# A change to a kernel

A Trainium2 kernel in Tile. Each change is traced through the code before it is run; then its result is given, and at the end why.

## The inputs

From the reference program:

~~~python
D_MODEL = 2048
BATCH = 1
SEQ = 512
DEPTH = 1
DEC_BATCH = 8
DEC_SEQ = 1
PAST_LEN = 2048
PAGE_SIZE = 128
N_HEADS = 8
N_KV_HEADS = 2
HEAD_DIM = 128
Q_PER_KV = N_HEADS // N_KV_HEADS
ATTN_WIDTH = N_HEADS * HEAD_DIM
KV_WIDTH = N_KV_HEADS * HEAD_DIM
IDX_HEADS = 16
IDX_DIM = 128
TOPK_MAX = 256
Q_BLOCK = 128
GMLP_WIDTH = 1024
GMLP_GROUPS = 8
GMLP_GROUP_DIM = GMLP_WIDTH // GMLP_GROUPS
CHUNK = 128
RMS_EPS = 1e-6
LN_EPS = 1e-5
SPLIT_SIZES = (ATTN_WIDTH, KV_WIDTH, KV_WIDTH, IDX_HEADS * IDX_DIM, IDX_HEADS, IDX_DIM, ATTN_WIDTH,
               GMLP_WIDTH, GMLP_WIDTH, GMLP_WIDTH, D_MODEL, D_MODEL)
IN_WIDTH = sum(SPLIT_SIZES)
kernel_name = "dsa_gmlp_gated_hybrid_step"
_first_inputs = setup_inputs
_narrow_inputs = setup_inputs
~~~

The reference program's inputs, by name, type and shape:

~~~text
x_prompt: float32 [1, 512, 2048]
x_sample: float32 [8, 1, 2048]
cache_k: float32 [1, 160, 128, 2, 128]
cache_v: float32 [1, 160, 128, 2, 128]
cache_k_idx: float32 [1, 160, 128, 128]
page_table: int32 [8, 16]
norm_in_g: float32 [1, 2048]
w_in: float32 [1, 2048, 11920]
w_proj_a: float32 [1, 1024, 2048]
w_proj_b: float32 [1, 1024, 2048]
w_out: float32 [1, 2048, 2048]
ln_g: float32 [1, 1024]
ln_b: float32 [1, 1024]
w_spatial: float32 [1, 8, 128, 128]
b_spatial: float32 [1, 8, 128]
norm_f_g: float32 [2048]
~~~

## The kernel

This version passes the check below. Parts that the changes do not touch are left out, as marked.

~~~python
from concourse import mybir
import concourse.bass as bass
import concourse.tile as tile
from concourse.masks import make_identity
from concourse._compat import with_exitstack
F32 = mybir.dt.float32
F32R = mybir.dt.float32r
I32 = mybir.dt.int32
U32 = mybir.dt.uint32
AF = mybir.ActivationFunctionType
ALU = mybir.AluOpType
AX = mybir.AxisListType
P = 128
D = 2048
NS = 8
S = 512
T = NS + S
HALF = T // 2
KT = D // P
NB = S // P
HD = 128
NIH = 16
GW = 1024
PAST = 2048
NPAGE = 16
TOPS = 256
TOPP = 128
C_Q, C_K, C_V, C_QI, C_WI, C_KI = 0, 1024, 1280, 1536, 3584, 3600
C_ZA, C_U, C_VB, C_ZB, C_GA, C_GB = 3728, 4752, 5776, 6800, 7824, 9872
SCALE = HD ** -0.5
WSCALE = (NIH ** -0.5) * (HD ** -0.5)
NEG = -1.0e30
GONE = -3.0e38
SLOTS = 37
LOOK = 2
GA_AHEAD = 4
NQI = T - P
DVE_SHARE = 0.9
DVE_MOST = 6000.0
def pos(c):
    return (c - 1) % NB
def off(c):
    return NS + P * pos(c)
@with_exitstack
def kernel_body(
    ctx, tc, x_prompt, x_sample, cache_k, cache_v, cache_k_idx, page_table, norm_in_g, w_in,
    w_proj_a, w_proj_b, w_out, ln_g, ln_b, w_spatial, b_spatial, norm_f_g,
    y_prompt, y_sample, new_k_p, new_v_p, new_ki_p, new_k_s, new_v_s, new_ki_s, new_gv_s,
):
    nc = tc.nc
    V = {"dve": 0.0, "credit": 0.0}
    class Counted:
        def __getattr__(self, name):
            f = getattr(nc.vector, name)
            def g(out, *a, **k):
# ... lines 56 to 58 left out
                if name in ("match_replace", "max_index"):
                    n = a[0].shape[-1] if name == "match_replace" else a[1].shape[-1]
                    n = max(n, out.shape[-1])
                elif name in ("max", "bn_stats", "tensor_reduce"):
                    src = k.get("in_", a[0] if a else None)
                    n = 1
                    for d in src.shape[1:]:
                        n *= d
                V["dve"] += 66 + n * (0.6 if name in ("tensor_scalar", "tensor_copy") else 1.042)
                return f(out, *a, **k)
            return g
    vec = Counted()
    const = ctx.enter_context(tc.tile_pool(name="const", bufs=1))
    hpool = ctx.enter_context(tc.tile_pool(name="hpool", bufs=1))
    wraw = ctx.enter_context(tc.tile_pool(name="wraw", bufs=3))
    wspl = ctx.enter_context(tc.tile_pool(name="wspl", bufs=LOOK + 1))
    pools = {}
    dram = ctx.enter_context(tc.tile_pool(name="scratch", bufs=1, space=bass.MemoryType.DRAM))
    psm = ctx.enter_context(tc.tile_pool(name="psm", bufs=2, space=bass.MemoryType.PSUM))
    pss = ctx.enter_context(tc.tile_pool(name="pss", bufs=4, space=bass.MemoryType.PSUM))
    ctx.enter_context(tc.manual_schedule())
    xp = x_prompt[0]
    xs = x_sample.rearrange("b o d -> (b o) d")
    yp = y_prompt[0]
    ys = y_sample.rearrange("b o d -> (b o) d")
    w_in2 = w_in[0]
    def TT(name, shape=(P, T), dt=F32):
        return pools["t"].tile(list(shape), dt, tag="t", name=name)
    def SB(name, shape=(P, 512)):
        return pss.tile(list(shape), F32, tag="s", name=name)
    def f32(ap):
        return ap.bitcast(F32)
    def mm3(out, ah, al, bh, bl, start, stop):
        nc.tensor.matmul(out, lhsT=ah, rhs=bh, start=start, stop=False)
        nc.tensor.matmul(out, lhsT=ah, rhs=bl, start=False, stop=False)
        nc.tensor.matmul(out, lhsT=al, rhs=bh, start=False, stop=stop)
    def sub(out, a, b):
        vec.tensor_tensor(out, a, b, op=ALU.subtract)
    def add(out, a, b):
        vec.tensor_tensor(out, a, b, op=ALU.add)
    def mul(out, a, b):
        vec.tensor_tensor(out, a, b, op=ALU.mult)
    def hilo(hi, lo, src):
        nc.scalar.activation(hi, src, AF.Copy)
        sub(lo, src, f32(hi))
    def halves(t):
        return t.rearrange("p (a n) -> p a n", a=2)
    ident = const.tile([P, P], F32, name="ident")
    make_identity(nc, ident)
    cbias = const.tile([P, P], F32, name="cbias")
    nc.gpsimd.memset(cbias, 0.0)
    nc.gpsimd.affine_select(out=cbias, in_=cbias, compare_op=ALU.is_ge, fill=NEG, base=0,
                            pattern=[[-1, P]], channel_multiplier=1)
    gT = const.tile([P, KT], F32, name="gT")
    newt = const.tile([P, 16], F32, name="newt")
    def rsqrt(r, v):
        n, w = v.shape
        nc.scalar.activation(r, v, AF.Sqrt)
        vec.reciprocal(r, r)
        t = newt[:n, :w]
        if w == 1:
            vec.scalar_tensor_tensor(t, r, v, r, op0=ALU.mult, op1=ALU.mult)
        else:
            mul(t, r, r)
            mul(t, t, v)
        vec.tensor_scalar(t, t, -0.5, 1.5, op0=ALU.mult, op1=ALU.add)
        mul(r, r, t)
    groups = []
    def group(ap, col, nk, rhs, evacs, cuts=((0, HALF), (HALF, T))):
        groups.append((ap, col, nk, rhs, evacs, cuts))
    hT_hi = hpool.tile([P, KT, T], F32R, name="hT_hi")
    hT_lo = hpool.tile([P, KT, T], F32R, name="hT_lo")
    def rhs_h(k):
        return hT_hi[:, k, :], hT_lo[:, k, :]
    raws = []
    chunks = []
    raw_tiles = {}
    spl_tiles = {}
    state = {"raw": 0, "ps": None}
    def build():
        for ap, col, nk, rhs, evacs, cuts in groups:
            r0 = len(raws)
            for kc in range(nk // 8):
                raws.append((ap, col, kc))
            for u in range(2):
                for kc in range(nk // 8):
                    chunks.append(dict(raw=r0 + kc, u=u, kc=kc, first=kc == 0, last=kc == nk // 8 - 1,
                                       free=u == 1, rhs=rhs, evac=evacs[u], cuts=cuts))
    def load_raw(halved=False):
        r = state["raw"]
        if r >= len(raws):
            return
        ap, col, kc = raws[r]
        t = wraw.tile([P, 8, 256], F32, name="raw")
        src = ap[kc * 1024:(kc + 1) * 1024, col:col + 256].rearrange("(k p) c -> p k c", p=P)
        for c0, c1 in ((0, P), (P, 2 * P)) if halved else ((0, 2 * P),):
            nc.sync.dma_start(t[:, :, c0:c1], src[:, :, c0:c1])
        raw_tiles[r] = t
        state["raw"] = r + 1
    def split(i):
        if i >= len(chunks):
            return
        ch = chunks[i]
        src = raw_tiles[ch["raw"]][:, :, ch["u"] * P:(ch["u"] + 1) * P]
        hi = wspl.tile([P, 8, P], F32R, name="whi")
        lo = wspl.tile([P, 8, P], F32R, name="wlo")
        for k in range(0, 8, 2 if i == 0 else 8):
            e = k + (2 if i == 0 else 8)
            hilo(hi[:, k:e], lo[:, k:e], src[:, k:e])
        spl_tiles[i] = (hi, lo)
        if ch["free"]:
            del raw_tiles[ch["raw"]]
            load_raw()
    def main_chunk(i, hook=None):
        ch = chunks[i]
        if ch["first"]:
            state["ps"] = psm.tile([P, 2, 512], F32, name="pm")
        ps = state["ps"]
        hi, lo = spl_tiles.pop(i)
        for k in range(8):
            kt = ch["kc"] * 8 + k
            if hook is not None:
                hook(kt)
            rh, rl = ch["rhs"](kt)
            for j, (w, a) in enumerate(((hi, rh), (hi, rl), (lo, rh))):
                for h, (t0, t1) in enumerate(ch["cuts"]):
                    nc.tensor.matmul(ps[:, h, :t1 - t0], lhsT=w[:, k, :], rhs=a[:, t0:t1],
                                     start=(ch["first"] and k == 0 and j == 0),
                                     stop=(ch["last"] and k == 7 and j == 2))
        return ps
    jobs, back = [], []
    def start(gen):
        jobs.append(gen)
    qsi = const.tile([P, NS, NIH], F32, name="qsi")
    qs = const.tile([P, NS, 8], F32, name="qs")
    zs = const.tile([P, 8, NS], F32, name="zs")
    wrow = const.tile([P, NB, NIH], F32, name="wrow")
    wrow_s = const.tile([NS, NIH], F32, name="wrow_s")
    kiTs = const.tile([P, NS], F32, name="kiTs")
    row = const.tile([NS, PAST + 1], F32, name="row")
    idxu = const.tile([NS, TOPS], U32, name="idxu")
    ridx = const.tile([P, 2, NS], I32, name="ridx")
    newm = const.tile([P, 2, NS], I32, name="newm")
    pt8 = const.tile([NS, NPAGE], I32, name="pt8")
    kidx_ix = const.tile([P, NS, 4], I32, name="kidx_ix")
    wsd = dram.tile([1, NS * NIH], F32, name="wsd")
    srd = dram.tile([NS, PAST], F32, name="srd")
    kd = dram.tile([NS, 256], F32, name="kd")
    vd = dram.tile([NS, 256], F32, name="vd")
    mixd = dram.tile([KT, P, T], F32, name="mixd")
    evacs_of = {}
    ob, oa = {}, {}
    def lz(name, *a):
        return lambda ps: evacs_of[name](*a)(ps)
    for j in range(0, 16, 2):
        group(w_in2, C_QI + j * P, KT, rhs_h, [lz("evac_qi", j), lz("evac_qi", j + 1)], ((0, NQI),))
    for kind, col in (("k", C_K), ("v", C_V)):
        group(w_in2, col, KT, rhs_h, [lz("evac_kv", kind, 0), lz("evac_kv", kind, 1)])
    for j in range(0, 8, 2):
        group(w_in2, C_VB + j * P, KT, rhs_h, [lz("evac_vb", j), lz("evac_vb", j + 1)])
    for j4 in (0, 4):
        for j in (j4, j4 + 2):
            group(w_in2, C_U + j * P, KT, rhs_h, [lz("evac_u", j), lz("evac_u", j + 1)])
        for j in (j4, j4 + 2):
            group(w_in2, C_ZB + j * P, KT, rhs_h, [lz("evac_zb", j), lz("evac_zb", j + 1)])
    for j in range(0, 16, 2):
        group(w_in2, C_GB + j * P, KT, rhs_h, [lz("evac_g", ("b", j)), lz("evac_g", ("b", j + 1))])
        group(w_proj_b[0], j * P, 8, lambda k: ob[k], [lz("evac_yb", j), lz("evac_yb", j + 1)])
    for j in range(0, 8, 2):
        group(w_in2, C_Q + j * P, KT, rhs_h, [lz("evac_q", j), lz("evac_q", j + 1)])
    for j in range(0, 8, 2):
        group(w_in2, C_ZA + j * P, KT, rhs_h, [lz("evac_za", j), lz("evac_za", j + 1)])
    ga = [(w_in2, C_GA + j * P, KT, rhs_h, [lz("evac_ga", j), lz("evac_ga", j + 1)]) for j in range(0, 16, 2)]
    ya = [(w_proj_a[0], j * P, 8, lambda k: oa[k], [lz("evac_ya", j), lz("evac_ya", j + 1)]) for j in range(0, 16, 2)]
    n = GA_AHEAD // 2
    order = ga[:n]
    for j in range(8):
        order.append(ya[j]) if j + n >= 8 else order.extend([ya[j], ga[j + n]])
    for g in order:
        group(*g)
    for j in range(0, 16, 2):
        group(w_out[0], j * P, KT, rhs_h, [lz("evac_out", j), lz("evac_out", j + 1)])
    build()
    sqw = const.tile([1, 1], F32, name="sqw")
    nc.scalar.activation(sqw, ident[:1, :1], AF.Sqrt)
    p0_cm = tc.tile_pool(name="rows", bufs=1)
    p0 = p0_cm.__enter__()
    xw = {}
    xst = p0.tile([NS, D], F32, name="xst")
    nc.sync.dma_start(xst, xs)
    for c in (1, 2, 3):
        xw[c] = p0.tile([P, D], F32, name=f"xw{c}")
        nc.sync.dma_start(xw[c], xp[c * P:(c + 1) * P])
        if c == 1:
            g16 = const.tile([KT, P], F32, name="g16")
            nc.sync.dma_start(g16, norm_in_g[0].rearrange("(k p) -> k p", p=P))
    load_raw(halved=True)
    load_raw()
    ptT = const.tile([NPAGE, NS], I32, name="ptT")
    nc.sync.dma_start(ptT, page_table.rearrange("b g -> g b"))
    nc.sync.dma_start(pt8, page_table)
    g16T = SB("g16T")
    nc.tensor.transpose(g16T[:, :KT], g16, ident[:KT, :KT])
    def kidx_rows_of():
        rhs9 = const.tile([NPAGE, NS + 1], F32, name="rhs9")
# ... lines 264 to 266 left out
        E16 = const.tile([NPAGE, P], F32, name="E16")
# ... lines 268 to 272 left out
        pcol = const.tile([P, 1], F32, name="pcol")
        nc.gpsimd.iota(pcol, pattern=[[0, 1]], base=0, channel_multiplier=1,
                       allow_small_or_imprecise_dtypes=True)
        q4 = const.tile([P, 4], F32, name="q4")
# ... lines 277 to 279 left out
        ps = SB("pgp")
        nc.tensor.matmul(ps[:, :NS + 1], lhsT=E16, rhs=rhs9, start=True, stop=True)
        yield
        seg4 = const.tile([P, 1], F32, name="seg4")
        vec.tensor_scalar(seg4, ps[:, NS:NS + 1], -32.0, None, op0=ALU.mult)
        vec.scalar_tensor_tensor(seg4, pcol, 4.0, seg4, op0=ALU.mult, op1=ALU.add)
        pg32 = const.tile([P, NS], F32, name="pg32")
        vec.tensor_scalar(pg32, ps[:, :NS], 32.0, seg4[:, 0:1], op0=ALU.mult, op1=ALU.add)
        vec.tensor_tensor(kidx_ix, pg32.unsqueeze(2).to_broadcast([P, NS, 4]),
                          q4.unsqueeze(1).to_broadcast([P, NS, 4]), op=ALU.add)
    ss = const.tile([P, 5, 2], F32, name="ss")
    rstd = const.tile([P, 5], F32, name="rstd")
    var = const.tile([P, 5], F32, name="var")
    junk = p0.tile([P, D], F32, name="junk")
    def square_sum(x, n, out):
        nc.scalar.activation(junk[:n], x, AF.Square, accum_out=out)
    def finish_stats(c, n, s):
        vec.tensor_scalar(var[:n, c:c + 1], s, 1.0 / D, 1e-6, op0=ALU.mult, op1=ALU.add)
        rsqrt(rstd[:n, c:c + 1], var[:n, c:c + 1])
    def row_tile(c, q):
        return xw[c][:, q * 512:(q + 1) * 512]
    def h_cols(ps, c0, c1, k):
        nc.scalar.activation(hT_hi[:, k, c0:c1], ps, AF.Copy, scale=gT[:, k:k + 1])
        vec.scalar_tensor_tensor(hT_lo[:, k, c0:c1], ps, gT[:, k:k + 1], f32(hT_hi[:, k, c0:c1]),
                                 op0=ALU.mult, op1=ALU.subtract)
    square_sum(xst, NS, ss[:NS, 4, 0:1])
    finish_stats(4, NS, ss[:NS, 4, 0:1])
    vec.tensor_scalar(xst, xst, rstd[:NS, 4:5], None, op0=ALU.mult)
    psx = SB("xsT", (P, KT, NS))
    for k in range(KT):
        nc.tensor.transpose(psx[:, k, :], xst[:, k * P:(k + 1) * P], ident[:NS, :NS])
    for c in (1, 2, 3):
        square_sum(xw[c], P, ss[:, c, 0:1])
        finish_stats(c, P, ss[:, c, 0:1])
        if c == 1:
            nc.scalar.activation(gT, g16T[:, :KT], AF.Copy)
        for q in range(4):
            vec.tensor_scalar(row_tile(c, q), row_tile(c, q), rstd[:, c:c + 1], None, op0=ALU.mult)
        if c == 1:
            xsg = const.tile([P, KT, NS], F32, name="xsg")
            mul(xsg, psx, gT.unsqueeze(2).to_broadcast([P, KT, NS]))
            hilo(hT_hi[:, :, 0:NS], hT_lo[:, :, 0:NS], xsg)
    def h_tile(k):
        if k >= KT:
            return
        ps = SB("xT")
        for c in (1, 2, 3):
            nc.tensor.transpose(ps[:, pos(c) * P:(pos(c) + 1) * P], xw[c][:, k * P:(k + 1) * P], ident)
        h_cols(ps[:, :3 * P], off(1), off(0), k)
    def first_block():
        x0 = [TT("x0", (P, 512)) for _ in range(4)]
        for q in range(4):
            nc.sync.dma_start(x0[q], xp[0:P, q * 512:(q + 1) * 512])
        yield
        jk = TT("jk", (P, 512))
        s4 = const.tile([P, 4], F32, name="s4")
        for q in range(4):
            nc.scalar.activation(jk, x0[q], AF.Square, accum_out=s4[:, q:q + 1])
        vec.tensor_reduce(ss[:, 0, 0:1], in_=s4, axis=AX.X, op=ALU.add)
        finish_stats(0, P, ss[:, 0, 0:1])
        for q in range(4):
            vec.tensor_scalar(x0[q], x0[q], rstd[:, 0:1], None, op0=ALU.mult)
        yield
        for k0 in range(0, KT, 4):
            ps = SB("x0T")
            for k in range(4):
                nc.tensor.transpose(ps[:, k * P:(k + 1) * P], x0[k0 // 4][:, k * P:(k + 1) * P], ident)
            yield
            for k in range(4):
                h_cols(ps[:, k * P:(k + 1) * P], off(0), T, k0 + k)
        start(wiki())
    wk_raw = []
    def load_wiki():
        for j in range(6):
            n = min(3, KT - 3 * j)
            t = TT("wkr", (P, n, 144))
            nc.sync.dma_start(t, w_in2[j * 384:j * 384 + n * P, C_WI:C_WI + 144].rearrange(
                "(k p) c -> p k c", p=P))
            wk_raw.append(t)
    def wiki():
# ... lines 360 to 365 left out
        yield
        def window(off):
            ps = SB("wkp")
            for k in range(KT):
                hi, lo = wk[k // 3]
                mm3(ps[:, :144], hT_hi[:, k, off:off + P], hT_lo[:, k, off:off + P],
                    hi[:, k % 3, :], lo[:, k % 3, :], k == 0, k == KT - 1)
            return ps
        kirow = TT("kirow", (P, NB, HD))
        kisr = TT("kisr", (NS, HD))
        def evac(c, ps):
            nc.scalar.activation(wrow[:, c, :], ps[:, :NIH], AF.Copy, scale=WSCALE)
            vec.tensor_copy(kirow[:, c, :], ps[:, NIH:144])
        p1, p2 = window(off(1)), window(off(2))
# ... lines 380 to 388 left out
        pt = SB("kiT")
# ... lines 390 to 403 left out
    qix = {}
    def evac_qi(h):
        def f(ps):
            hi, lo = TT("qih", (P, NQI), F32R), TT("qil", (P, NQI), F32R)
            hilo(hi, lo, ps[:, 0, :NQI])
            nc.scalar.activation(qsi[:, :, h], ps[:, 0, :NS], AF.Copy)
            qix[h] = (hi, lo)
        return f
# ... lines 412 to 441 left out
    def prompt_top():
        for b in (1, 2, 3):
            add(acc[b][:, P * b:], acc[b][:, P * b:], cbias)
        top = const.tile([P, NB, 8], F32, name="top")
        for _ in range(TOPP // 8):
            for b in (3, 2, 1):
                vec.max(top[:, b, :], acc[b])
                vec.match_replace(acc[b], top[:, b, :], acc[b], GONE)
                yield
        for b in (1, 2, 3):
            vec.tensor_scalar(acc[b], acc[b], GONE, NEG, op0=ALU.not_equal, op1=ALU.mult)
# ... lines 453 to 455 left out
    def gather_kidx(i):
        if i >= len(pieces):
            return
        b, q = pieces[i]
        t = TT("kg", (P, 512))
        nc.gpsimd.indirect_dma_start(
            out=t, out_offset=None, in_=kidx_rows,
            in_offset=bass.IndirectOffsetOnAxis(ap=kidx_ix[:, b, q:q + 1], axis=0))
        kg[i] = t
# ... lines 465 to 526 left out
    def sample_top():
        tops = const.tile([NS, 8], F32, name="tops")
        for r in range(TOPS // 8):
            ix = idxu[:, r * 8:(r + 1) * 8]
            for op in range(3):
                if op == 0:
                    vec.max(tops, row)
                elif op == 1:
                    vec.max_index(ix, tops, row)
                else:
                    vec.match_replace(row, tops, row, GONE)
                yield
        dl = const.tile([NS, NPAGE], F32, name="dl")
        io = const.tile([NS, NPAGE], F32, name="io")
        nc.gpsimd.iota(io, pattern=[[1, NPAGE]], base=0, channel_multiplier=0,
                       allow_small_or_imprecise_dtypes=True)
        dd = const.tile([NS, NPAGE], F32, name="dd")
        vec.tensor_copy(dl, pt8)
        sub(dl, dl, io)
        vec.tensor_scalar(dl, dl, 128.0, None, op0=ALU.mult)
        vec.tensor_copy(dd, dl)
        sub(dd[:, 1:], dl[:, 1:], dl[:, :NPAGE - 1])
        idf = TT("idf", (NS, TOPS))
        new = TT("new", (NS, TOPS))
        rf = TT("rf", (NS, TOPS))
        hot = TT("hot", (NS, TOPS))
        vec.tensor_copy(idf, idxu)
        vec.tensor_scalar(new, idf, float(PAST) - 0.5, None, op0=ALU.is_gt)
        vec.tensor_scalar(idf, idf, float(PAST - 1), None, op0=ALU.min)
        yield
        for j in range(NPAGE):
            vec.tensor_scalar(hot, idf, 128.0 * j - 0.5, dd[:, j:j + 1], op0=ALU.is_gt, op1=ALU.mult)
            add(rf, idf if j == 0 else rf, hot)
            if j % 4 == 3:
                yield
        start(sample_rows(rf, new))
    def sample_rows(rf, new):
        pt = SB("ridp", (P, 4, NS))
        for hh in range(2):
            nc.tensor.transpose(pt[:, hh, :], rf[:, hh * P:(hh + 1) * P], ident[:NS, :NS])
            nc.tensor.transpose(pt[:, 2 + hh, :], new[:, hh * P:(hh + 1) * P], ident[:NS, :NS])
        yield
        vec.tensor_copy(ridx, pt[:, 0:2, :])
        vec.tensor_copy(newm, pt[:, 2:4, :])
        V["ridx"] = True
    kf, vrows = {}, {}
    kvs = {"k": const.tile([NS, 2, HD], F32, name="krow_s"), "v": const.tile([NS, 2, HD], F32, name="vrow_s")}
    def evac_kv(kind, j):
        def f(ps):
            t = TT("kvf", (P, T))
            nc.scalar.activation(halves(t), ps[:, :, :HALF], AF.Copy)
            if kind == "k":
                kf[j] = t
            start(kv_rows(kind, j, t))
        return f
    def kv_rows(kind, j, t):
        pt = SB("kvp")
        for c in range(NB):
            nc.tensor.transpose(pt[:, c * P:(c + 1) * P], t[:, off(c):off(c) + P], ident)
        yield
        r = TT("kvr", (P, NB, HD))
        vec.tensor_copy(r, pt.rearrange("p (c d) -> p c d", c=NB))
        out = (new_k_p if kind == "k" else new_v_p)[0, 0, :, j, :]
# ... lines 590 to 592 left out
        p2 = SB("kvs")
# ... lines 594 to 599 left out
    G = {}
    def gmlp_setup():
# ... lines 602 to 628 left out
        ones = const.tile([1, P], F32, name="ones1")
# ... lines 630 to 634 left out
        G["w00"] = const.tile([P, 8], F32, name="w00")
        vec.tensor_copy(G["w00"], p0[:, :8])
    vr, vsr = {}, [None, None]
    stats = const.tile([P, NB, 8, 6], F32, name="stats")
    stats_s = const.tile([NS, 8, 6], F32, name="stats_s")
    mv = const.tile([P, 5, 2], F32, name="mv")
    lrs = const.tile([P, 5], F32, name="lrs")
    vnTs = const.tile([P, 8, NS], F32, name="vnTs")
    pre, tz = {}, {}
    def evac_vb(g):
        def f(ps):
            t = TT("vbf", (P, T))
            nc.scalar.activation(halves(t), ps[:, :, :HALF], AF.Gelu)
            start(vb_rows(g, t))
        return f
    def vb_rows(g, t):
        pt = SB("vbp")
        for c in range(NB):
            nc.tensor.transpose(pt[:, c * P:(c + 1) * P], t[:, off(c):off(c) + P], ident)
        p2 = SB("vbs")
        nc.tensor.transpose(p2[:NS, :P], t[:, :NS], ident)
        yield
        if g % 4 == 0:
            vsr[g // 4] = TT("vsr", (NS, 512))
        vr[g] = TT("vr", (P, NB, P))
        nc.scalar.activation(vr[g], pt.rearrange("p (c d) -> p c d", c=NB), AF.Copy)
        sl = vsr[g // 4][:, (g % 4) * P:(g % 4 + 1) * P]
        vec.tensor_copy(sl, p2[:NS, :P])
        for c in range(NB):
            vec.bn_stats(stats[:, c, g, :], vr[g][:, c, :])
        vec.bn_stats(stats_s[:, g, :], sl)
        if g == 7:
            yield
            for c in range(NB):
                vec.bn_aggr(mv[:, c, :], stats[:, c, :, :])
            nc.gpsimd.memset(mv[:, 4, :], 1.0)
            vec.bn_aggr(mv[:NS, 4, :], stats_s)
            vec.tensor_scalar(var, mv[:, :, 1], 1e-5, None, op0=ALU.add)
            rsqrt(lrs, var)
            yield
            for a in range(2):
                vec.tensor_scalar(vsr[a], vsr[a], mv[:NS, 4, 0:1], lrs[:NS, 4:5],
                                        op0=ALU.subtract, op1=ALU.mult)
                mul(vsr[a], vsr[a], G["lng"][a][:NS])
                add(vsr[a], vsr[a], G["lnb"][a][:NS])
                nc.gpsimd.dma_start(new_gv_s[0, :, 0, a * 512:(a + 1) * 512], vsr[a])
            p3 = SB("vnTp", (P, 8, NS))
            for k in range(8):
                nc.tensor.transpose(p3[:, k, :], vsr[k // 4][:, (k % 4) * P:(k % 4 + 1) * P], ident[:NS, :NS])
            yield
            vec.tensor_copy(vnTs, p3)
            for k in range(8):
                for c in range(NB):
                    vec.tensor_scalar(vr[k][:, c, :], vr[k][:, c, :], mv[:, c, 0:1], lrs[:, c:c + 1],
                                            op0=ALU.subtract, op1=ALU.mult)
                gsl = slice((k % 4) * P, (k % 4 + 1) * P)
                mul(vr[k], vr[k], G["lng"][k // 4][:, gsl].unsqueeze(1).to_broadcast([P, NB, P]))
                add(vr[k], vr[k], G["lnb"][k // 4][:, gsl].unsqueeze(1).to_broadcast([P, NB, P]))
                G["vn"] = k + 1
                if k % 2 == 1:
                    yield
    def evac_u(g):
        def f(ps):
            t = TT("uf", (P, T))
            nc.scalar.activation(halves(t), ps[:, :, :HALF], AF.Gelu)
            pre[g] = t
            start(mixing(g))
        return f
    def mixing(g):
        while G.get("vn", 0) <= g or "w00" not in G:
            yield
        wT = G["wT"][g // 4][:, g % 4, :]
        pt = SB("mxp")
        for c in range(NB):
            nc.tensor.matmul(pt[:, pos(c) * P:(pos(c) + 1) * P], lhsT=vr[g][:, c, :], rhs=wT, start=True, stop=True)
        yield
        bs = G["bs"][g // 4][:, (g % 4) * P:(g % 4 + 1) * P]
        m = TT("mx", (P, T))
        vec.tensor_tensor(m[:, NS:].rearrange("p (c t) -> p c t", c=NB),
                                pt.rearrange("p (c t) -> p c t", c=NB),
                                bs.unsqueeze(1).to_broadcast([P, NB, P]), op=ALU.add)
        vec.tensor_scalar(m[:, :NS], vnTs[:, g, :], G["w00"][:, g:g + 1], bs[:, 0:1],
                                op0=ALU.mult, op1=ALU.add)
        mul(pre[g], pre[g], m)
        G[("pre", g)] = True
    def evac_zb(g):
        def f(ps):
            t = TT("zf", (P, T))
            nc.scalar.activation(halves(t), ps[:, :, :HALF], AF.Silu)
            tz[g] = t
            start(gate_b(g))
        return f
    def gate_b(g):
        while ("pre", g) not in G:
            yield
        t = tz.pop(g)
        mul(t, t, pre.pop(g))
        ob[g] = (TT("obh", (P, T), F32R), TT("obl", (P, T), F32R))
        hilo(ob[g][0], ob[g][1], t)
    sig = {}
    def evac_g(key):
        def f(ps):
            t = TT("sg", (P, T))
            nc.scalar.activation(halves(t), ps[:, :, :HALF], AF.Sigmoid)
            sig[key] = t
        return f
    def evac_yb(d):
        def f(ps):
            t = TT("yb", (P, T))
            vec.tensor_tensor(halves(t), ps[:, :, :HALF], halves(sig.pop(("b", d))), op=ALU.mult)
            nc.gpsimd.dma_start(mixd[d], t)
        return f
    oT = {}
    kv_cur = {}
    def kv_split(kv):
        kh, kl = TT("kTh", (P, S), F32R), TT("kTl", (P, S), F32R)
        hilo(kh[:, :P], kl[:, :P], kf[kv][:, off(0):])
        hilo(kh[:, P:], kl[:, P:], kf[kv][:, off(1):off(0)])
        vh, vl = TT("vh", (P, NB, HD), F32R), TT("vl", (P, NB, HD), F32R)
        hilo(vh, vl, vrows[kv])
        kv_cur[kv] = (kh, kl, vh, vl)
    def evac_q(h):
        def f(ps):
            if h % 4 == 0:
                kv_split(h // 4)
            hi, lo = TT("qh", (P, T), F32R), TT("ql", (P, T), F32R)
            nc.scalar.activation(halves(hi), ps[:, :, :HALF], AF.Copy, scale=SCALE)
            vec.scalar_tensor_tensor(halves(lo), ps[:, :, :HALF], SCALE, f32(halves(hi)),
                                           op0=ALU.mult, op1=ALU.subtract)
            vec.tensor_scalar(qs[:, :, h], ps[:, 0, :NS], SCALE, None, op0=ALU.mult)
            start(attend(h, hi, lo))
            if h == 7:
                start(sample_attend())
        return f
    def attend(h, qh, ql):
        kh, kl, vh, vl = kv_cur[h // 4]
        sA, sB, sC = SB("sA"), SB("sB"), SB("sC")
        at = {3: sA[:, :512], 2: sB[:, :384], 1: sC[:, :256], 0: sB[:, 384:512]}
# ... lines 773 to 779 left out
        mx = const.tile([P, 4], F32, name="mx4", bufs=2)
        sm = const.tile([P, 4], F32, name="sm4", bufs=2)
# ... lines 782 to 812 left out
    def evac_za(h):
        def f(ps):
            t = TT("za", (P, T))
            nc.scalar.activation(halves(t), ps[:, :, :HALF], AF.Silu)
            start(gate_a(h, t))
        return f
    def gate_a(h, t):
        while h not in oT:
            yield
        vec.tensor_copy(zs[:, h, :], t[:, :NS])
        mul(t[:, NS:], t[:, NS:], oT.pop(h))
        oa[h] = (TT("oah", (P, T), F32R), TT("oal", (P, T), F32R))
        hilo(oa[h][0][:, NS:], oa[h][1][:, NS:], t[:, NS:])
        V["za"] = V.get("za", 0) + 1
    krows = cache_k[0].rearrange("n s k d -> (n s) (k d)")
    vrows_c = cache_v[0].rearrange("n s k d -> (n s) (k d)")
    def sample_attend():
# ... lines 830 to 833 left out
        def gather(kind, b):
            t = TT(kind + "g", (P, 2, 256))
            for hh in range(2):
                nc.gpsimd.indirect_dma_start(
                    out=t[:, hh, :], out_offset=None, in_=krows if kind == "k" else vrows_c,
                    in_offset=bass.IndirectOffsetOnAxis(ap=ridx[:, hh, b:b + 1], axis=0))
            got[kind, b] = t
            if b % 2 == 0:
                u = TT(kind + "n", (P, 2, 256))
                nc.gpsimd.dma_start(u, (kd if kind == "k" else vd)[b:b + 2].rearrange(
                    "b c -> (b c)").partition_broadcast(P))
                bc[kind, b] = u
        def fixed(kind, b):
            t = got.pop((kind, b))
            vec.copy_predicated(t, newm[:, :, b:b + 1].to_broadcast([P, 2, 256]),
                                      bc[kind, b - b % 2][:, b % 2, :].unsqueeze(1).to_broadcast([P, 2, 256]))
            return t
# ... lines 851 to 886 left out
        pt = SB("srP")
# ... lines 888 to 890 left out
        m = const.tile([64, 1], F32, name="sm_m")
        l = const.tile([64, 1], F32, name="sm_l")
        pr = TT("sprob", (64, 256))
        vec.tensor_reduce(m, in_=pt[:64, :256], axis=AX.X, op=ALU.max)
# ... lines 895 to 898 left out
        p2 = SB("spT", (P, 2, 64))
# ... lines 900 to 924 left out
    def load_part(d):
        if d < KT:
            part[d] = TT("part", (P, T))
            nc.gpsimd.dma_start(part[d], mixd[d])
    def evac_ga(d):
        f0 = evac_g(("a", d))
        def f(ps):
            f0(ps)
            if d == 2:
                load_part(0)
                load_part(1)
            if d == KT - 1:
                start(mix_split())
        return f
    def evac_ya(d):
        def f(ps):
            t = TT("mixt", (P, T))
            vec.tensor_tensor(halves(t), ps[:, :, :HALF], halves(sig.pop(("a", d))), op=ALU.mult)
            add(t, t, part.pop(d))
            mix[d] = t
            load_part(d + 2)
        return f
    def mix_split():
        d = 0
        while d < KT:
            n = 0
            while d in mix and n < 4:
                hilo(hT_hi[:, d, :], hT_lo[:, d, :], mix.pop(d))
                d += 1
                n += 1
            if d < KT:
                yield
        yield from load_x()
    xr = {}
    def load_x():
        for q in range(4):
            xr["g", q] = TT("gf", (P, 512))
            nc.gpsimd.dma_start(xr["g", q], norm_f_g[q * 512:(q + 1) * 512].partition_broadcast(P))
            for c in range(NB):
                xr[c, q] = TT("xr", (P, 512))
                nc.gpsimd.dma_start(xr[c, q], xp[c * P:(c + 1) * P, q * 512:(q + 1) * 512])
            xr[4, q] = TT("xrs", (NS, 512))
            nc.gpsimd.dma_start(xr[4, q], xs[:, q * 512:(q + 1) * 512])
            if q % 2 == 1:
                yield
    fss = const.tile([P, 5, KT], F32, name="fss")
    nc.gpsimd.memset(fss, 0.0)
    def evac_out(d):
        def f(ps):
            t = TT("of", (P, T))
            nc.scalar.activation(halves(t), ps[:, :, :HALF], AF.Copy)
            start(out_rows(d, t))
        return f
    def out_rows(d, t):
        pt = SB("outp")
        for c in range(NB):
            nc.tensor.transpose(pt[:, c * P:(c + 1) * P], t[:, off(c):off(c) + P], ident)
        p2 = SB("outs")
        nc.tensor.transpose(p2[:NS, :P], t[:, :NS], ident)
        yield
        q, o = d // 4, (d % 4) * P
        junk = TT("junk6", (P, P))
        for c in range(5):
            n = P if c < 4 else NS
            x = xr[c, q][:, o:o + P]
            add(x, x, pt[:, c * P:(c + 1) * P] if c < 4 else p2[:NS, :P])
            nc.scalar.activation(junk[:n], x, AF.Square, accum_out=fss[:n, c, d:d + 1])
            nc.gpsimd.tensor_tensor(x, x, xr["g", q][:n, o:o + P], op=ALU.mult)
    def finish():
        r = const.tile([P, 5], F32, name="frs")
        vec.tensor_reduce(var, in_=fss, axis=AX.X, op=ALU.add)
        vec.tensor_scalar(var, var, 1.0 / D, 1e-6, op0=ALU.mult, op1=ALU.add)
        rsqrt(r, var)
        i = 0
        for c in range(5):
            n = P if c < 4 else NS
            for q in range(4):
                x = xr[c, q]
                if i % 3 == 1:
                    nc.scalar.activation(x, x, AF.Copy, scale=r[:n, c:c + 1])
                else:
                    vec.tensor_scalar(x, x, r[:n, c:c + 1], None, op0=ALU.mult)
                dst = yp[c * P:(c + 1) * P] if c < 4 else ys
                (nc.sync if i % 2 == 0 else nc.scalar).dma_start(dst[:, q * 512:(q + 1) * 512], x)
                i += 1
    evacs_of.update(evac_qi=evac_qi, evac_kv=evac_kv, evac_vb=evac_vb, evac_u=evac_u, evac_zb=evac_zb, evac_g=evac_g, evac_yb=evac_yb, evac_q=evac_q, evac_za=evac_za, evac_ga=evac_ga, evac_ya=evac_ya, evac_out=evac_out)
    load_raw()
    for i in range(LOOK):
        split(i)
    h_tile(0)
    h_tile(1)
    pending = []
    def slot_ns(i):
        return 24 * sum((t1 - t0) / 2.4 + 2.8 for t0, t1 in chunks[i]["cuts"])
    for i in range(len(chunks)):
        split(i + LOOK)
        for f, ps in pending:
            f(ps)
        pending = []
        ps = main_chunk(i, (lambda kt: h_tile(kt + 2)) if i < 2 else None)
        if chunks[i]["last"]:
            pending.append((chunks[i]["evac"], ps))
        if i == 1:
            p0_cm.__exit__(None, None, None)
            tpool = ctx.enter_context(tc.tile_pool(name="tpool", bufs=SLOTS))
            pools["t"] = tpool
            load_wiki()
            start(first_block())
# ... lines 1033 to 1039 left out
        V["dve"] = 0.0
        while back and V["credit"] > 0:
            if next(back[0], 0) == 0:
                back.pop(0)
            V["credit"] -= V["dve"]
            V["dve"] = 0.0
    for f, ps in pending:
        f(ps)
    while jobs:
        for j in list(jobs):
            if next(j, 0) == 0:
                jobs.remove(j)
    finish()
_INS = ["x_prompt", "x_sample", "cache_k", "cache_v", "cache_k_idx", "page_table", "norm_in_g", "w_in",
        "w_proj_a", "w_proj_b", "w_out", "ln_g", "ln_b", "w_spatial", "b_spatial", "norm_f_g"]
_OUTS = [(1, 512, 2048), (8, 1, 2048), (1, 1, 512, 2, 128), (1, 1, 512, 2, 128), (1, 1, 512, 128),
         (1, 8, 1, 2, 128), (1, 8, 1, 2, 128), (1, 8, 1, 128), (1, 8, 1, 1024)]
def kernel(**inputs):
# ... lines 1058 to 1064 left out
    for name in _INS:
        a = _np.ascontiguousarray(inputs[name])
        arrays[f"in_{name}_dram"] = a
        args.append(nc.dram_tensor(f"in_{name}_dram", a.shape, _mybir.dt.from_np(a.dtype), kind="ExternalInput").ap())
    for i, shape in enumerate(_OUTS):
        args.append(nc.dram_tensor(f"out_{i}_dram", shape, _mybir.dt.float32, kind="ExternalOutput").ap())
    with _tile.TileContext(nc) as tc:
        kernel_body(tc, *args)
    r = _run(nc, [arrays], core_ids=[0])
    return tuple(r.results[0][f"out_{i}_dram"] for i in range(len(_OUTS)))
~~~

## The check

Each version is built for the chip and then run in the instruction-level simulator with its race detector on. The run must end, and the outputs must be finite and agree with the reference within bounds. A version can fail by a data race, a semaphore race, a deadlock, NaN or inf, wrong values, a read of memory that it has not written, or a refusal by the build. The simulator fills memory that was never written with NaN and refuses most reads of bytes that still belong to an earlier tile. Tile gives a tile its slot at its first write; tiles of one tag take their slots in the order in which the code first writes them, while other ready work may be reordered; a deadlock over slots is found when the kernel is built. The race detector takes semaphore waits and drains, with what follows from them, as order. Queue order serves between TensorE's matmuls and transposes, except in the row-tile case below; on another engine it does not order a compute instruction's write after an earlier compute instruction's read, whatever the distance. It also counts as data races, when nothing orders them, two engines on one PSUM bank and 32-partition quadrant, reads included; two matmuls from different row tiles of one tiling mode into one bank and quadrant; and two Pool instructions in which different Q7 cores both read or both write the same 16 partitions, the cores being counted from each operand's start partition. A wait on an engine's compute instruction covers its earlier compute instructions. Most reads of SBUF or PSUM bytes last written under another tensor's name are refused, padding included.

## Change 1, to the kernel above

~~~diff
--- before.py
+++ after.py
@@ -31,10 +31,12 @@
 WSCALE = (NIH ** -0.5) * (HD ** -0.5)
 NEG = -1.0e30
 GONE = -3.0e38
-SLOTS = 37
+SLOTS = 33
 LOOK = 2
 GA_AHEAD = 4
 NQI = T - P
+TAIL = ((0, NS + 2 * P, 0, 0), (NS + 2 * P, NS + 3 * P, 1, 0), (NS + 3 * P, T, 1, P))
+TAIL_C = ((4, 1, 2), (3,), (0,))
 DVE_SHARE = 0.9
 DVE_MOST = 6000.0
 def pos(c):
@@ -71,7 +73,7 @@
     const = ctx.enter_context(tc.tile_pool(name="const", bufs=1))
     hpool = ctx.enter_context(tc.tile_pool(name="hpool", bufs=1))
     wraw = ctx.enter_context(tc.tile_pool(name="wraw", bufs=3))
-    wspl = ctx.enter_context(tc.tile_pool(name="wspl", bufs=LOOK + 1))
+    wspl = ctx.enter_context(tc.tile_pool(name="wspl", bufs=4))
     pools = {}
     dram = ctx.enter_context(tc.tile_pool(name="scratch", bufs=1, space=bass.MemoryType.DRAM))
     psm = ctx.enter_context(tc.tile_pool(name="psm", bufs=2, space=bass.MemoryType.PSUM))
@@ -124,8 +126,8 @@
         vec.tensor_scalar(t, t, -0.5, 1.5, op0=ALU.mult, op1=ALU.add)
         mul(r, r, t)
     groups = []
-    def group(ap, col, nk, rhs, evacs, cuts=((0, HALF), (HALF, T))):
-        groups.append((ap, col, nk, rhs, evacs, cuts))
+    def group(ap, col, nk, rhs, evacs, cuts=((0, HALF, 0, 0), (HALF, T, 1, 0)), tail=None):
+        groups.append((ap, col, nk, rhs, evacs, cuts, tail))
     hT_hi = hpool.tile([P, KT, T], F32R, name="hT_hi")
     hT_lo = hpool.tile([P, KT, T], F32R, name="hT_lo")
     def rhs_h(k):
@@ -136,14 +138,17 @@
     spl_tiles = {}
     state = {"raw": 0, "ps": None}
     def build():
-        for ap, col, nk, rhs, evacs, cuts in groups:
-            r0 = len(raws)
-            for kc in range(nk // 8):
+        for ap, col, nk, rhs, evacs, cuts, tail in groups:
+            r0, n = len(raws), nk // 8
+            for kc in range(n):
                 raws.append((ap, col, kc))
-            for u in range(2):
-                for kc in range(nk // 8):
-                    chunks.append(dict(raw=r0 + kc, u=u, kc=kc, first=kc == 0, last=kc == nk // 8 - 1,
-                                       free=u == 1, rhs=rhs, evac=evacs[u], cuts=cuts))
+            passes = [(None, cuts)] if tail is None else [(ci, (c,)) for ci, c in enumerate(tail)]
+            for ci, cs in passes:
+                for u in range(2):
+                    for kc in range(n):
+                        chunks.append(dict(
+                            raw=r0 + kc, u=u, kc=kc, first=kc == 0, last=kc == n - 1, rhs=rhs, cuts=cs,
+                            new=not ci, final=ci is None or ci == len(passes) - 1, ci=ci, evac=evacs[u]))
     def load_raw(halved=False):
         r = state["raw"]
         if r >= len(raws):
@@ -156,33 +161,35 @@
         raw_tiles[r] = t
         state["raw"] = r + 1
     def split(i):
-        if i >= len(chunks):
+        if i >= len(chunks) or not chunks[i]["new"]:
             return
         ch = chunks[i]
         src = raw_tiles[ch["raw"]][:, :, ch["u"] * P:(ch["u"] + 1) * P]
         hi = wspl.tile([P, 8, P], F32R, name="whi")
         lo = wspl.tile([P, 8, P], F32R, name="wlo")
-        for k in range(0, 8, 2 if i == 0 else 8):
-            e = k + (2 if i == 0 else 8)
+        for k in range(0, 8, 4 if i == 0 else 8):
+            e = k + (4 if i == 0 else 8)
             hilo(hi[:, k:e], lo[:, k:e], src[:, k:e])
-        spl_tiles[i] = (hi, lo)
-        if ch["free"]:
+        spl_tiles[ch["raw"], ch["u"]] = (hi, lo)
+        if ch["u"] == 1:
             del raw_tiles[ch["raw"]]
             load_raw()
     def main_chunk(i, hook=None):
         ch = chunks[i]
-        if ch["first"]:
-            state["ps"] = psm.tile([P, 2, 512], F32, name="pm")
-        ps = state["ps"]
-        hi, lo = spl_tiles.pop(i)
+        if ch["first"] and ch["new"]:
+            state["ps", ch["u"]] = psm.tile([P, 2, 512], F32, name="pm")
+        ps = state["ps", ch["u"]]
+        hi, lo = spl_tiles[ch["raw"], ch["u"]]
+        if ch["final"]:
+            del spl_tiles[ch["raw"], ch["u"]]
         for k in range(8):
             kt = ch["kc"] * 8 + k
             if hook is not None:
                 hook(kt)
             rh, rl = ch["rhs"](kt)
             for j, (w, a) in enumerate(((hi, rh), (hi, rl), (lo, rh))):
-                for h, (t0, t1) in enumerate(ch["cuts"]):
-                    nc.tensor.matmul(ps[:, h, :t1 - t0], lhsT=w[:, k, :], rhs=a[:, t0:t1],
+                for t0, t1, bank, o in ch["cuts"]:
+                    nc.tensor.matmul(ps[:, bank, o:o + t1 - t0], lhsT=w[:, k, :], rhs=a[:, t0:t1],
                                      start=(ch["first"] and k == 0 and j == 0),
                                      stop=(ch["last"] and k == 7 and j == 2))
         return ps
@@ -195,7 +202,9 @@
     wrow = const.tile([P, NB, NIH], F32, name="wrow")
     wrow_s = const.tile([NS, NIH], F32, name="wrow_s")
     kiTs = const.tile([P, NS], F32, name="kiTs")
-    row = const.tile([NS, PAST + 1], F32, name="row")
+    top_cm = tc.tile_pool(name="toppool", bufs=1, side="right")
+    toppool = top_cm.__enter__()
+    row = toppool.tile([NS, PAST + 1], F32, name="row")
     idxu = const.tile([NS, TOPS], U32, name="idxu")
     ridx = const.tile([P, 2, NS], I32, name="ridx")
     newm = const.tile([P, 2, NS], I32, name="newm")
@@ -209,9 +218,9 @@
     evacs_of = {}
     ob, oa = {}, {}
     def lz(name, *a):
-        return lambda ps: evacs_of[name](*a)(ps)
+        return lambda *b: evacs_of[name](*a)(*b)
     for j in range(0, 16, 2):
-        group(w_in2, C_QI + j * P, KT, rhs_h, [lz("evac_qi", j), lz("evac_qi", j + 1)], ((0, NQI),))
+        group(w_in2, C_QI + j * P, KT, rhs_h, [lz("evac_qi", j), lz("evac_qi", j + 1)], ((0, NQI, 0, 0),))
     for kind, col in (("k", C_K), ("v", C_V)):
         group(w_in2, col, KT, rhs_h, [lz("evac_kv", kind, 0), lz("evac_kv", kind, 1)])
     for j in range(0, 8, 2):
@@ -237,7 +246,8 @@
     for g in order:
         group(*g)
     for j in range(0, 16, 2):
-        group(w_out[0], j * P, KT, rhs_h, [lz("evac_out", j), lz("evac_out", j + 1)])
+        group(w_out[0], j * P, KT, rhs_h, [lz("evac_out", j), lz("evac_out", j + 1)],
+              tail=TAIL if j == 14 else None)
     build()
     sqw = const.tile([1, 1], F32, name="sqw")
     nc.scalar.activation(sqw, ident[:1, :1], AF.Sqrt)
@@ -248,7 +258,9 @@
     nc.sync.dma_start(xst, xs)
     for c in (1, 2, 3):
         xw[c] = p0.tile([P, D], F32, name=f"xw{c}")
-        nc.sync.dma_start(xw[c], xp[c * P:(c + 1) * P])
+        for a in range(2):
+            cols = slice(a * (D // 2), (a + 1) * (D // 2))
+            nc.sync.dma_start(xw[c][:, cols], xp[c * P:(c + 1) * P, cols])
         if c == 1:
             g16 = const.tile([KT, P], F32, name="g16")
             nc.sync.dma_start(g16, norm_in_g[0].rearrange("(k p) -> k p", p=P))
@@ -292,7 +304,9 @@
     var = const.tile([P, 5], F32, name="var")
     junk = p0.tile([P, D], F32, name="junk")
     def square_sum(x, n, out):
-        nc.scalar.activation(junk[:n], x, AF.Square, accum_out=out)
+        for a in range(2):
+            cols = slice(a * (D // 2), (a + 1) * (D // 2))
+            nc.scalar.activation(junk[:n, cols], x[:, cols], AF.Square, accum_out=out[:, a:a + 1])
     def finish_stats(c, n, s):
         vec.tensor_scalar(var[:n, c:c + 1], s, 1.0 / D, 1e-6, op0=ALU.mult, op1=ALU.add)
         rsqrt(rstd[:n, c:c + 1], var[:n, c:c + 1])
@@ -302,19 +316,21 @@
         nc.scalar.activation(hT_hi[:, k, c0:c1], ps, AF.Copy, scale=gT[:, k:k + 1])
         vec.scalar_tensor_tensor(hT_lo[:, k, c0:c1], ps, gT[:, k:k + 1], f32(hT_hi[:, k, c0:c1]),
                                  op0=ALU.mult, op1=ALU.subtract)
-    square_sum(xst, NS, ss[:NS, 4, 0:1])
+    square_sum(xst, NS, ss[:NS, 4, :])
+    add(ss[:NS, 4, 0:1], ss[:NS, 4, 0:1], ss[:NS, 4, 1:2])
     finish_stats(4, NS, ss[:NS, 4, 0:1])
     vec.tensor_scalar(xst, xst, rstd[:NS, 4:5], None, op0=ALU.mult)
     psx = SB("xsT", (P, KT, NS))
     for k in range(KT):
         nc.tensor.transpose(psx[:, k, :], xst[:, k * P:(k + 1) * P], ident[:NS, :NS])
     for c in (1, 2, 3):
-        square_sum(xw[c], P, ss[:, c, 0:1])
+        square_sum(xw[c], P, ss[:, c, :])
+        add(ss[:, c, 0:1], ss[:, c, 0:1], ss[:, c, 1:2])
         finish_stats(c, P, ss[:, c, 0:1])
         if c == 1:
             nc.scalar.activation(gT, g16T[:, :KT], AF.Copy)
-        for q in range(4):
-            vec.tensor_scalar(row_tile(c, q), row_tile(c, q), rstd[:, c:c + 1], None, op0=ALU.mult)
+        if c < 3:
+            vec.tensor_scalar(xw[c], xw[c], rstd[:, c:c + 1], None, op0=ALU.mult)
         if c == 1:
             xsg = const.tile([P, KT, NS], F32, name="xsg")
             mul(xsg, psx, gT.unsqueeze(2).to_broadcast([P, KT, NS]))
@@ -322,6 +338,8 @@
     def h_tile(k):
         if k >= KT:
             return
+        if k % 4 == 0:
+            vec.tensor_scalar(row_tile(3, k // 4), row_tile(3, k // 4), rstd[:, 3:4], None, op0=ALU.mult)
         ps = SB("xT")
         for c in (1, 2, 3):
             nc.tensor.transpose(ps[:, pos(c) * P:(pos(c) + 1) * P], xw[c][:, k * P:(k + 1) * P], ident)
@@ -559,6 +577,8 @@
             add(rf, idf if j == 0 else rf, hot)
             if j % 4 == 3:
                 yield
+        top_cm.__exit__(None, None, None)
+        pools["t2"] = ctx.enter_context(tc.tile_pool(name="tpool2", bufs=4, side="right"))
         start(sample_rows(rf, new))
     def sample_rows(rf, new):
         pt = SB("ridp", (P, 4, NS))
@@ -678,6 +698,7 @@
                 mul(vsr[a], vsr[a], G["lng"][a][:NS])
                 add(vsr[a], vsr[a], G["lnb"][a][:NS])
                 nc.gpsimd.dma_start(new_gv_s[0, :, 0, a * 512:(a + 1) * 512], vsr[a])
+            yield
             p3 = SB("vnTp", (P, 8, NS))
             for k in range(8):
                 nc.tensor.transpose(p3[:, k, :], vsr[k // 4][:, (k % 4) * P:(k % 4 + 1) * P], ident[:NS, :NS])
@@ -691,8 +712,7 @@
                 mul(vr[k], vr[k], G["lng"][k // 4][:, gsl].unsqueeze(1).to_broadcast([P, NB, P]))
                 add(vr[k], vr[k], G["lnb"][k // 4][:, gsl].unsqueeze(1).to_broadcast([P, NB, P]))
                 G["vn"] = k + 1
-                if k % 2 == 1:
-                    yield
+                yield
     def evac_u(g):
         def f(ps):
             t = TT("uf", (P, T))
@@ -938,7 +958,7 @@
         return f
     def evac_ya(d):
         def f(ps):
-            t = TT("mixt", (P, T))
+            t = (pools["t2"] if 8 <= d < 12 else pools["t"]).tile([P, T], F32, tag="t", name="mixt")
             vec.tensor_tensor(halves(t), ps[:, :, :HALF], halves(sig.pop(("a", d))), op=ALU.mult)
             add(t, t, part.pop(d))
             mix[d] = t
@@ -957,6 +977,7 @@
         yield from load_x()
     xr = {}
     def load_x():
+        nc.scalar.activation(sqw, ident[:1, :1], AF.Sqrt)
         for q in range(4):
             xr["g", q] = TT("gf", (P, 512))
             nc.gpsimd.dma_start(xr["g", q], norm_f_g[q * 512:(q + 1) * 512].partition_broadcast(P))
@@ -970,60 +991,75 @@
     fss = const.tile([P, 5, KT], F32, name="fss")
     nc.gpsimd.memset(fss, 0.0)
     def evac_out(d):
-        def f(ps):
+        def f(ps, ci=None):
             t = TT("of", (P, T))
-            nc.scalar.activation(halves(t), ps[:, :, :HALF], AF.Copy)
-            start(out_rows(d, t))
+            if ci is None:
+                nc.scalar.activation(halves(t), ps[:, :, :HALF], AF.Copy)
+                start(out_rows(d, t, (0, 1, 2, 3, 4), 0))
+            else:
+                t0, t1, bank, o = TAIL[ci]
+                nc.scalar.activation(t[:, t0:t1], ps[:, bank, o:o + t1 - t0], AF.Copy)
+                start(out_rows(d, t, TAIL_C[ci], ci))
         return f
-    def out_rows(d, t):
+    def out_rows(d, t, cs, ci):
         pt = SB("outp")
-        for c in range(NB):
-            nc.tensor.transpose(pt[:, c * P:(c + 1) * P], t[:, off(c):off(c) + P], ident)
-        p2 = SB("outs")
-        nc.tensor.transpose(p2[:NS, :P], t[:, :NS], ident)
-        yield
+        for c in cs:
+            if c < 4:
+                nc.tensor.transpose(pt[:, c * P:(c + 1) * P], t[:, off(c):off(c) + P], ident)
+        if 4 in cs:
+            p2 = SB("outs")
+            nc.tensor.transpose(p2[:NS, :P], t[:, :NS], ident)
+        if d < KT - 1:
+            yield
         q, o = d // 4, (d % 4) * P
-        junk = TT("junk6", (P, P))
-        for c in range(5):
+        junk6 = TT("junk6", (P, P))
+        for c in cs:
             n = P if c < 4 else NS
             x = xr[c, q][:, o:o + P]
             add(x, x, pt[:, c * P:(c + 1) * P] if c < 4 else p2[:NS, :P])
-            nc.scalar.activation(junk[:n], x, AF.Square, accum_out=fss[:n, c, d:d + 1])
-            nc.gpsimd.tensor_tensor(x, x, xr["g", q][:n, o:o + P], op=ALU.mult)
-    def finish():
-        r = const.tile([P, 5], F32, name="frs")
-        vec.tensor_reduce(var, in_=fss, axis=AX.X, op=ALU.add)
-        vec.tensor_scalar(var, var, 1.0 / D, 1e-6, op0=ALU.mult, op1=ALU.add)
-        rsqrt(r, var)
-        i = 0
-        for c in range(5):
+            nc.scalar.activation(junk6[:n], x, AF.Square, accum_out=fss[:n, c, d:d + 1])
+            (vec if d == KT - 1 else nc.gpsimd).tensor_tensor(x, x, xr["g", q][:n, o:o + P], op=ALU.mult)
+        if d == KT - 1:
+            finish(cs, ci)
+    frs = const.tile([P, 5], F32, name="frs")
+    def finish(cs, ci):
+        for c in sorted(cs):
             n = P if c < 4 else NS
+            v, r = var[:n, c:c + 1], frs[:n, c:c + 1]
+            vec.tensor_reduce(v, in_=fss[:n, c, :], axis=AX.X, op=ALU.add)
+            vec.tensor_scalar(v, v, 1.0 / D, 1e-6, op0=ALU.mult, op1=ALU.add)
+            rsqrt(r, v)
+            dst = yp[c * P:(c + 1) * P] if c < 4 else ys
             for q in range(4):
                 x = xr[c, q]
-                if i % 3 == 1:
-                    nc.scalar.activation(x, x, AF.Copy, scale=r[:n, c:c + 1])
+                if q % 2 == 1:
+                    nc.scalar.activation(x, x, AF.Copy, scale=r)
                 else:
-                    vec.tensor_scalar(x, x, r[:n, c:c + 1], None, op0=ALU.mult)
-                dst = yp[c * P:(c + 1) * P] if c < 4 else ys
-                (nc.sync if i % 2 == 0 else nc.scalar).dma_start(dst[:, q * 512:(q + 1) * 512], x)
-                i += 1
+                    vec.tensor_scalar(x, x, r, None, op0=ALU.mult)
+                (nc.scalar if q % 2 == 1 and c == 0 else nc.sync).dma_start(dst[:, q * 512:(q + 1) * 512], x)
     evacs_of.update(evac_qi=evac_qi, evac_kv=evac_kv, evac_vb=evac_vb, evac_u=evac_u, evac_zb=evac_zb, evac_g=evac_g, evac_yb=evac_yb, evac_q=evac_q, evac_za=evac_za, evac_ga=evac_ga, evac_ya=evac_ya, evac_out=evac_out)
     load_raw()
-    for i in range(LOOK):
-        split(i)
     h_tile(0)
+    split(0)
     h_tile(1)
+    def hook(kt):
+        if kt == 3:
+            split(1)
+        if kt == 6:
+            split(2)
+        h_tile(kt + 2)
     pending = []
     def slot_ns(i):
-        return 24 * sum((t1 - t0) / 2.4 + 2.8 for t0, t1 in chunks[i]["cuts"])
+        return 24 * sum((t1 - t0) / 2.4 + 2.8 for t0, t1, _, _ in chunks[i]["cuts"])
     for i in range(len(chunks)):
-        split(i + LOOK)
-        for f, ps in pending:
-            f(ps)
+        if i:
+            split(i + LOOK)
+        for f, a in pending:
+            f(*a)
         pending = []
-        ps = main_chunk(i, (lambda kt: h_tile(kt + 2)) if i < 2 else None)
+        ps = main_chunk(i, hook if i < 2 else None)
         if chunks[i]["last"]:
-            pending.append((chunks[i]["evac"], ps))
+            pending.append((chunks[i]["evac"], (ps,) if chunks[i]["ci"] is None else (ps, chunks[i]["ci"])))
         if i == 1:
             p0_cm.__exit__(None, None, None)
             tpool = ctx.enter_context(tc.tile_pool(name="tpool", bufs=SLOTS))
@@ -1043,13 +1079,12 @@
                 back.pop(0)
             V["credit"] -= V["dve"]
             V["dve"] = 0.0
-    for f, ps in pending:
-        f(ps)
+    for f, a in pending:
+        f(*a)
     while jobs:
         for j in list(jobs):
             if next(j, 0) == 0:
                 jobs.remove(j)
-    finish()
 _INS = ["x_prompt", "x_sample", "cache_k", "cache_v", "cache_k_idx", "page_table", "norm_in_g", "w_in",
         "w_proj_a", "w_proj_b", "w_out", "ln_g", "ln_b", "w_spatial", "b_spatial", "norm_f_g"]
 _OUTS = [(1, 512, 2048), (8, 1, 2048), (1, 1, 512, 2, 128), (1, 1, 512, 2, 128), (1, 1, 512, 128),
~~~

### Trace

1. Hunks in order.
- Constants: `SLOTS` 37 to 33; `TAIL` and `TAIL_C` are new.
- `wspl` bufs 3 to 4 (tags whi and wlo).
- `group`/`build`: four-field cuts and an optional `tail` that repeats a group's chunks once per cut.
- `split`/`main_chunk`: keys (raw, u), PSUM tile kept per u, output at `ps[:, bank, o:...]`.
- `row` moves from `const` to `toppool` on the right side; `lz` takes more arguments.
- `xw` loads and square sums are done in halves; scaling is whole-tile for c 1 and 2, and for c 3 happens inside `h_tile`.
- `sample_top` closes `toppool` and opens `tpool2` (4 slots).
- `vb_rows`: more yields. `evac_ya` puts d 8..11 in `tpool2`. `load_x` writes `sqw` again.
- `evac_out`, `out_rows`, `finish` work per column set. The start-up splits move into a hook.

2. Tail geometry. NS=8, T=520. The cuts are (0,264,0,0), (264,392,1,0), (392,520,1,128). Since `pos(c) = (c-1) % 4`, off(1)=8, off(2)=136, off(3)=264, off(0)=392. Set 0 needs columns 0..263 for c 4, 1, 2; set 1 needs 264..391 for c 3; set 2 needs 392..519 for c 0. Each `of` tile is written over exactly what its `out_rows` transposes, so no unwritten column of `t` is read. Bank use is at most 264 columns in bank 0 and 256 in bank 1, under 512.

3. Does the start flag of set 2 harm set 1, both being in bank 1? The Trainium skill's PSUM page says `first_mm` clears the bits of the whole bank and leaves the data. Set 1 of the same u has already had `last and k == 7 and j == 2`; nothing more accumulates there. The first set 2 matmul overwrites its 128 columns and sets their bits; the other 47 matmuls add. In ordinary groups the two start matmuls at k=0, j=0 go to different banks. The sums are right.

4. Can ScalarE read bank 1 (set 1 evacuation) while TensorE writes it for set 2? Tail order is set 0 u0 kc0, kc1, u1 kc0, kc1, then set 1, then set 2. The d=14 set 1 evacuation is issued before the u1 chunks of set 1, and d=15's before set 2's first chunk. Both precede the next write to their own tile, and Tile orders same-bank accesses by two engines within one tensor. Closed by its bank tracking.

5. `psm` slots: `if ch["first"] and ch["new"]`, with `new=not ci`, is true for ci None and 0 only. The tail allocates one tile for u0 and one for u1, two slots for two tiles, with nothing allocated later. No cycle.

6. `wspl`: with L the first tail chunk, i=L-2 splits L, i=L-1 splits L+1, i=L splits L+2, i=L+1 splits L+3. Live tiles at i=L+1: L, L+1, L+2, L+3, four in four slots. Later `split` calls return on `not chunks[i]["new"]` or at the list's end. Deletion waits for `final`. With 3 slots this would stick; with 4 it does not.

7. Start-up: chunk 0 = (raw 0,u0), 1 = (raw 1,u0), 2 = (raw 0,u1), 3 = (raw 1,u1). Chunk 0 has kt 0..7, so the hook makes split(1) at kt 3 and split(2) at kt 6. At i=1, split(3) runs and kt is 8..15, so the hook does not repeat a split. i=2 splits 4. Every split precedes its use. split(2) frees raw 0 and loads raw 3; raws 0, 1, 2 were loaded by the three `load_raw` calls.

8. Is the c=3 scaling applied once before each transpose? `h_tile(k)` scales quarter k//4 at k=0, 4, 8, 12, before transposing that k. Quarter 0 serves k 0..3, quarter 3 serves 12..15, and kt 14, 15 return early. `rstd[:,3:4]` was written earlier. Halved sums land in `ss[..., 0]` and `[..., 1]`, both allocated by `[P, 5, 2]`, and are added before `finish_stats`.

9. Can `finish` for a set run before d=14's update of the same rows? `out_rows(14)` yields once; d=15 not at all. d=14 is started at the beginning of set 0's chunk (u1,kc0), d=15 two iterations later. The main job loop is in left-out lines; if each job is stepped once per iteration, d=14 steps in (u1,kc0) and (u1,kc1) and is complete before d=15 starts. For set 2, d=14 starts at iteration N-2 and finishes at N-1; d=15 starts after the loop. d=13, started at L, is complete at L+1.

10. Operands of `finish`: `fss[:n, c, :]` has all 16 columns for c in the set; `frs` is created before any call; `rsqrt` with w=1 takes the `scalar_tensor_tensor` path. `p2` is bound only when 4 is in cs and read only when c=4. The DVE multiply at d=15 is SBUF to SBUF, and GpSimd touches no PSUM. All five c are covered once, four q each, so every output row is written.

11. Space, per partition: `wspl` +2·8·128·4 = +8192; tpool -4·2080 = -8320; `row` 8196 leaves const, and the right side then holds max(8196, 4·2080=8320), +124. Net -4 bytes, before padding of a few tens. In the first phase rows (40960) replaces tpool (33·2080=68640), so that phase is not the peak. No growth that matters.

12. `row` lifetime: printed uses end in the 32 rounds of `sample_top`; afterwards only `idxu` is read. `top_cm.__exit__` follows in program order, and the right side has no other pool, so the order of closing is sound. New tiles on those bytes wait for the release as `tpool` does after `rows`. Is `t2` there by `evac_ya(8)`? `start(sample_rows)` comes right after it, and the printed `gate_a` fills only `oa[...][:, NS:]`; the first 8 columns must come from the sample attention, which gathers with `ridx`. Its waiting lines are left out, but ya0 already needs it, well before d=8.

13. Slot count at the end of the ya phase: with ga7 evacuated, mix 0..11 = 12 tiles, sig 12..15 = 4, part 2, oa 16: 34 in all. Four of them are now in `tpool2`, leaving 30 of 33; the old margin was 3 of 37, the same. At d=7: mix 8, sig 4, part 2, oa 16 = 30. `tpool2` gets exactly d 8..11, four tiles, so it never waits. `load_x` takes 24 after mix is emptied and oa is done; `of` and junk6 fit in 9.

14. Earlier phases now have 33 slots without help. In the gmlp phase printed holders are vr 8, vsr 2, G about 8, kf 2, v rows about 2, three masks: about 25 before transient tiles. After zb: ob 16, about 7 long-lived, plus sig and yb. Attention and sample attention are partly left out, so their peak cannot be formed. This stays the open risk, a slot deadlock.

15. New yields in `vb_rows`: vn = g+1 is reached about iteration U0+5+g, while mixing(g) starts at U0+2+2g. mixing(0) spins a few iterations, and the loop condition holds it. gate_b comes from iteration U0+10 on and waits for `("pre", g)`. `vr` tiles live a little longer, with a few more slots held but no missed dependence.

16. Weighing: no printed line yields a race, unwritten read or wrong sum. The riskiest new access is set 2's matmul into bank 1 next to set 1's evacuation, closed by Tile's bank ordering and the completed group. What remains is a possible slot deadlock in hidden attention code with 33 slots, then a build limit. The forecast is a pass.

Verdict before the run: it passes the check (chance of passing: 77 in 100).

### Result

The version passed the check.

## Why change 1 passed

A near version deadlocked:

~~~text
DeadlockException: Deadlock detected!
Tile raw_14242 (needed by I-14243, InstDMACopy from kernel.py::160) is waiting for a slot of tag 'raw' (without tag= or offset=, a tile's tag is its name) of pool 'wraw' (bufs=3); all of that tag's slots are held by raw_13956, raw_14016, raw_14125.
[cut]
~~~

From that version to this one:

~~~diff
--- before.py
+++ after.py
@@ -959,5 +959,5 @@
     def evac_ya(d):
         def f(ps):
-            t = (pools["t2"] if d >= KT - 4 else pools["t"]).tile([P, T], F32, tag="t", name="mixt")
+            t = (pools["t2"] if 8 <= d < 12 else pools["t"]).tile([P, T], F32, tag="t", name="mixt")
             vec.tensor_tensor(halves(t), ps[:, :, :HALF], halves(sig.pop(("a", d))), op=ALU.mult)
             add(t, t, part.pop(d))
~~~

The place most easily broken is the tag `t` of `tpool`, cut from 37 slots to 33. Gates run ahead of the projections, and `mix_split` starts only at `d == KT - 1`. When the gate tile of d=15 is first written, 16 `oah`/`oal`, mix 0..11 (12), sig 12..15 (4) and part 12, 13 (2) are live: 34.

The line that keeps it right is `pools["t2"] if 8 <= d < 12 else pools["t"]`. It moves four of those mix tiles to `tpool2`, so `tpool` holds 30 of 33, the margin of 3 that 34 of 37 had. Each of the four `tpool2` slots is taken once.

The near version used `d >= KT - 4`. The tiles it moved, d 12..15, come after that peak. All 34 then need `tpool`, one too many. The write of the last gate tile waits for a slot, while `mix_split`, which would empty mix tiles, is issued only after it. The message names `raw`, with its three slots held. Likely that is the far end of the chain: under `manual_schedule` the waiting gate write on ScalarE holds up the splits behind it, so no raw tile is released.

The rule, from the message and the code: tiles live at once under a tag must not exceed its `bufs` if every release that would free a slot depends on the waiting write, or on work behind it in an engine's fixed order.

On a chip. No chip run of this version is shown, and a pass in the simulator leaves that open.

The trace in hindsight. The forecast was right. Step 13 decided it: its sum 12 + 4 + 2 + 16 = 34, less four in `tpool2`, gives 30 of 33, and the near version's run fits that same sum. One detail of step 15 is false: `mixing(g)` starts at U0+2+2g only for g 0..3, because the four ZB columns of the first half (eight chunks) come before `evac_u(4)`, so for g 4..7 it starts at U0+10+2g. The later start only gives `vn` more time, so the step's conclusion stands. Steps 9 and 12 rested on left-out lines, the job loop and the waiting in `sample_attend`. Step 14 left the attention-phase peak open because `attend` and `sample_attend` are not fully printed, and its figure of about 25 includes holders assumed from hidden code. The pass settles for the build that 33 slots suffice there, and the simulator run showed no fault in the two orders that steps 9 and 12 assumed. Step 13 did not ask which range of d the extra pool must cover, which is what the near version got wrong.

To carry over. When a pool is shrunk and some tiles of its tag are moved to a second pool, count the live tiles at the peak and check that the moved ones are already live then, rather than written after it.
